# A change to a kernel

A Trainium2 kernel in Tile. Each change is traced through the code before it is run; then its result is given, and at the end why.

## The inputs

From the reference program:

~~~python
D_MODEL = 1024
BATCH = 1
SEQ = 2048
DEPTH = 1
GRID_W = 64
NA_W = D_MODEL // 2
NA_HEAD_DIM = 64
NA_HEADS = NA_W // NA_HEAD_DIM
NA_KH = 8
NA_KW = 16
ML_W = D_MODEL // 2
ML_HEADS = 4
ML_HEAD_DIM = ML_W // ML_HEADS
MIX_W = NA_W + ML_W
ML_CHUNK = 64
CONV_W = 5
EPS = 1e-6
IN_SPLITS = (NA_W,) * 4 + (ML_W,) * 5 + (ML_HEADS,) * 4
IN_W = 4 * NA_W + 5 * ML_W + 4 * ML_HEADS
kernel_name = 'hybrid_natten2d_bimlstm_block'
_drawn_inputs = setup_inputs
def setup_inputs(seed: int = 0) -> dict:
    key = jax.random.key(seed)
    ks = jax.random.split(key, 14)
    D = D_MODEL
    x = jax.random.normal(ks[0], (BATCH, SEQ, D), jnp.float32)
    c = jax.random.normal(ks[1], (BATCH, D), jnp.float32)
    w_ada = jax.random.normal(ks[2], (DEPTH, D, 3 * D), jnp.float32) * (0.5 * D ** -0.5)
    b_ada = jax.random.normal(ks[3], (DEPTH, 3 * D), jnp.float32) * 0.02
    norm_w = 1.0 + 0.1 * jax.random.normal(ks[4], (DEPTH, D), jnp.float32)
    w_in = jax.random.normal(ks[5], (DEPTH, D, IN_W), jnp.float32) * (D ** -0.5)
    n_main = 4 * NA_W + 5 * ML_W
    fgate_base = jnp.linspace(3.0, 6.0, ML_HEADS, dtype=jnp.float32)
    gk = jax.random.split(ks[6], 5)
    b_in = jnp.concatenate([
        0.02 * jax.random.normal(gk[0], (DEPTH, n_main), jnp.float32),
        0.1 * jax.random.normal(gk[1], (DEPTH, ML_HEADS), jnp.float32),
        fgate_base + 0.1 * jax.random.normal(gk[2], (DEPTH, ML_HEADS), jnp.float32),
        0.1 * jax.random.normal(gk[3], (DEPTH, ML_HEADS), jnp.float32),
        fgate_base + 0.1 * jax.random.normal(gk[4], (DEPTH, ML_HEADS), jnp.float32),
    ], axis=-1)
    conv_w = jax.random.normal(ks[7], (DEPTH, CONV_W, 2 * ML_W), jnp.float32) * (CONV_W ** -0.5)
    conv_b = 0.02 * jax.random.normal(ks[8], (DEPTH, 2 * ML_W), jnp.float32)
    rpb = 0.1 * jax.random.normal(ks[9], (DEPTH, NA_HEADS, 2 * NA_KH - 1, 2 * NA_KW - 1), jnp.float32)
    ml_norm_w = 1.0 + 0.1 * jax.random.normal(ks[10], (DEPTH, ML_W), jnp.float32)
    w_out = jax.random.normal(ks[11], (DEPTH, MIX_W, D), jnp.float32) * (MIX_W ** -0.5)
    final_norm_w = 1.0 + 0.1 * jax.random.normal(ks[12], (D,), jnp.float32)
    return {'x': x, 'c': c, 'w_ada': w_ada, 'b_ada': b_ada, 'norm_w': norm_w, 'w_in': w_in,
            'b_in': b_in, 'conv_w': conv_w, 'conv_b': conv_b, 'rpb': rpb, 'ml_norm_w': ml_norm_w,
            'w_out': w_out, 'final_norm_w': final_norm_w}
def setup_inputs(seed=0):
    import zlib
    import numpy as np
    out = dict(_drawn_inputs(seed))
    spreads = {}
    factors = {'b_ada': 3.871, 'norm_w': 2.874, 'conv_b': 49.926, 'rpb': 8.0, 'ml_norm_w': 3.844}
    for name, (base, spread) in spreads.items():
        noise = np.random.default_rng([zlib.crc32(name.encode()), seed]).standard_normal(out[name].shape)
        drawn = base * np.exp(spread * noise) if base else spread * noise
        out[name] = __import__('jax').numpy.asarray(drawn.astype(out[name].dtype))
    for name, factor in factors.items():
        out[name] = (out[name] * factor).astype(out[name].dtype)
    return out
~~~

## The kernel

This version passes the check below. Parts that the changes do not touch are left out, as marked.

~~~python
import itertools
from contextlib import ExitStack
import concourse.bass as bass
import concourse.tile as tile
from concourse import mybir
from concourse.masks import make_identity
F32 = mybir.dt.float32
F32R = mybir.dt.float32r
AF = mybir.ActivationFunctionType
ALU = mybir.AluOpType
PSUM = bass.MemoryType.PSUM
DRAM = bass.MemoryType.DRAM
P = 128
D = 1024
T = 2048
KT = D // P
NG = 4
GT = 512
# ... lines 19 to 47 left out
class Kernel:
# ... lines 49 to 73 left out
    def scratch(self):
# ... lines 75 to 83 left out
        self.d_wo = d.tile([KT, P, D], F32, name="d_wo")
# ... lines 85 to 91 left out
    def constants(self):
# ... lines 93 to 103 left out
        self.gT = c.tile([P, KT], F32, name="gT")
        self.shT = c.tile([P, KT], F32, name="shT")
# ... lines 106 to 113 left out
    def phase1(self):
# ... lines 115 to 119 left out
        self.hhi, self.hlo = [], []
# ... lines 121 to 130 left out
        for nm, pl in (("a", wa), ("b", wb)):
            self.wslot.append(tuple(pl.tile([P, KT, 272 if nm == "a" else 256], F32R, name=f"w{part}_{nm}") for part in ("hi", "lo")))
# ... lines 133 to 139 left out
        self.pp = self.pool(ps1a, "pp", bufs=4, space=PSUM)
        self.tp = self.pool(ps1a, "tp", bufs=3, space=PSUM)
        self.sp = self.pool(ps1a, "sp", bufs=1, space=PSUM)
# ... lines 143 to 156 left out
    def token_tiles(self, g):
        for part, held in (("hi", self.hhi), ("lo", self.hlo)):
            held.append(self.hpools[g].tile([P, KT, GT], F32R, tag=f"h{part}{g}", name=f"h{part}{g}"))
    def stage_tile(self, name):
        self.stages.reverse()
        return self.stages[1].tile([P, 1032], F32, tag="st", name=name).rearrange("p (o c) -> p o c", o=4)
    def load_w(self, blk, slot, halves=(0, 1)):
        for part in self.raw_w(blk, slot, halves):
            part()
    def raw_w(self, blk, slot, halves=(0, 1)):
        nc = self.nc
        hi, lo = self.wslot[slot]
        def part(half):
            raw = self.raw.tile([P, 4, 256], F32, tag=f"raw{half}", name=f"raw_{blk}_{half}")
            nc.sync.dma_start(raw, self.w_main[blk, :, 4 * half : 4 * half + 4, :])
            ks = slice(4 * half, 4 * half + 4)
            def run(eng=nc.gpsimd):
                nc.scalar.activation(hi[:, ks, :256], raw, AF.Copy)
                step = eng.tensor_tensor(lo[:, ks, :256], raw, hi[:, ks, :256].bitcast(F32), ALU.subtract)
                if blk > 2 and eng is nc.vector:
                    self.behind(step, self.evicted)
            return run
        return [part(half) for half in halves]
    def start(self, left):
        nc = self.nc
        ada_s = ExitStack()
        ada = self.pool(ada_s, "ada", bufs=1)
        xp = self.xpool
        cact = ada.tile([P, KT], F32, name="cact")
        bias = ada.tile([P, 24], F32, name="bada")
        nw = ada.tile([P, KT], F32, name="nw")
        xt, xs = {}, {}
        def load_x(tt):
            g, j = divmod(tt, 4)
            if g in (1, 2):
                if j == 0:
                    xs[g] = self.hpools[g + 1].tile([P, 4, D], F32, tag=f"hhi{g + 1}", name=f"xs_{g}")
                t = xs[g][:, j, :]
            else:
                t = xp.tile([P, D], F32, tag="x", bufs=4, name=f"x_{tt}")
            nc.sync.dma_start(t, self.x[tt * P : (tt + 1) * P, :])
            xt[tt] = t
        def square(tt, ssq):
            junk = xp.tile([P, D], mybir.dt.bfloat16, tag="junk", bufs=1, name=f"junk_{tt}")
            nc.scalar.activation(junk, xt[tt], AF.Square, accum_out=ssq[:, tt % 4 : tt % 4 + 1])
        def roots(tts, ssq):
            rst = xp.tile([P, 4], F32, tag="rst", bufs=2, name=f"rst_{tts[0]}")
            nc.vector.tensor_scalar(ssq, ssq, 1.0 / D, EPS, ALU.mult, ALU.add)
            self.rsqrt(xp, rst, ssq, f"x{tts[0]}")
            return rst
        def scale_x(tt, rst):
            r = rst[:, tt % 4 : tt % 4 + 1]
            if tt < 4:
                nc.scalar.activation(xt[tt], xt[tt], AF.Copy, scale=r)
            else:
                nc.vector.tensor_scalar(xt[tt], xt[tt], r, None, ALU.mult)
        def ada_load(e, kt):
            w = sums[e, kt] = ada.tile([P, 2, 256], F32, tag="wada", bufs=12, name=f"wada_{e}_{kt}")
            src = self.w_ada[kt * P : (kt + 1) * P, 0 : 2 * D].rearrange("p (a c) -> p a c", a=2)
            nc.sync.dma_start(w, src[:, :, e * 256 : (e + 1) * 256])
        def added(e, left, right):
            for j in range(4):
                left_tile = left[:, j // 2, (j % 2) * P : (j % 2 + 1) * P]
                groups[e] -= 1
                nc.tensor.matmul(mods[e][:, j : j + 1], left_tile, right, start=False, stop=groups[e] == 0)
        def opened(e):
            groups[e] = 4 * (1 + len(direct[e]))
            mods[e] = self.sp.tile([P, 4], F32, tag="sp", name=f"mod_{e}")
            nc.tensor.matmul(mods[e], self.ident, bias[:, 4 * e : 4 * e + 4], start=True, stop=False)
        def summed(e, kt):
            w, c = sums.pop((e, kt)), cact[:, kt : kt + 1]
            if kt in direct[e]:
                added(e, w, c)
            elif kt == 0:
                acc[e] = ada.tile([P, 2, 256], F32, tag="acc", bufs=2, name=f"acc_{e}")
                nc.vector.tensor_scalar(acc[e], w, c, None, ALU.mult)
            else:
                nc.vector.scalar_tensor_tensor(acc[e], w, c, acc[e], ALU.mult, ALU.add)
            next(stream, None)
        def total(e):
            added(e, acc.pop(e), self.ones[:, 0:1])
        def columns(e):
            ks, ps = slice(2 * e, 2 * e + 2), mods.pop(e)
            for j in range(2):
# ... lines 241 to 247 stand in the diff
            if k not in tps:
                tps[k] = self.tp.tile([P, GT], F32, tag="tp", name=f"tp_0_{k}")
            for tt in tts:
                nc.tensor.transpose(tps[k][:, tt * P : (tt + 1) * P], xt[tt][:, k * P : (k + 1) * P], self.ident)
        def first_h(k):
            hi = self.hhi[0][:, k, :]
            tp = tps.pop(k)
            h = xp.tile([P, GT], F32, tag="h", bufs=2, name=f"h_0_{k}")
            for dst in (hi, h):
                nc.scalar.activation(dst, tp, AF.Identity, bias=self.shT[:, k : k + 1], scale=self.gT[:, k : k + 1])
            return lambda: nc.vector.tensor_tensor(self.hlo[0][:, k, :], h, hi.bitcast(F32), ALU.subtract)
        def make_h(tiles, k):
            g, o = divmod(tiles[0], 4)
            n = len(tiles) * P
            tp = self.tp.tile([P, GT], F32, tag="tp", name=f"tp_{tiles[0]}_{k}")[:, :n]
            for j, tt in enumerate(tiles):
                nc.tensor.transpose(tp[:, j * P : (j + 1) * P], xt[tt][:, k * P : (k + 1) * P], self.ident)
            hi, lo = (part[g][:, k, o * P : o * P + n] for part in (self.hhi, self.hlo))
            nc.scalar.activation(hi, tp, AF.Identity, bias=self.shT[:, k : k + 1], scale=self.gT[:, k : k + 1])
            h = xp.tile([P, GT], F32, tag="h", bufs=2, name=f"h_{tiles[0]}_{k}")[:, :n]
            nc.vector.tensor_scalar(h, tp, self.gT[:, k : k + 1], self.shT[:, k : k + 1], ALU.mult, ALU.add)
            nc.gpsimd.tensor_tensor(lo, h, hi.bitcast(F32), ALU.subtract)
        four = [0, 1, 2, 3]
        raws = []
        def loads():
            for e in range(4):
                for kt in range(KT):
                    ada_load(e, kt)
                    yield
                if e == 1:
                    raws.extend(self.raw_w(0, 0, (1,)))
        stream = loads()
        nc.gpsimd.memset(self.big, BIG)
        nc.scalar.dma_start(cact, self.cT)
        for tt in four:
            load_x(tt)
        nc.scalar.activation(cact, cact, AF.Silu)
        nc.scalar.dma_start(bias, self.b_ada)
        nc.scalar.dma_start(nw, self.norm_w)
        raws.extend(self.raw_w(0, 0, (0,)))
        rg = xp.tile([P, KT, 16], F32, name="rg")
        nc.sync.dma_start(rg, self.w_gate)
        for _ in range(12):
            next(stream)
        hi, lo = self.wslot[0]
        ssq = xp.tile([P, 4], F32, tag="ssq", bufs=2, name="ssq")
        for tt in four:
            square(tt, ssq)
        rst = roots(four, ssq)
        dense = self.pp.tile([P, GT], F32, tag="pp", name="dense")
        for n in range(24):
            nc.tensor.matmul(dense[:, :240], self.ident, self.big, start=True, stop=True)
        opened(0)
        for kt in (0, 2):
            summed(0, kt)
        raws[0](nc.vector)
        nc.scalar.activation(hi[:, :, 256:], rg, AF.Copy)
        nc.vector.tensor_tensor(lo[:, :, 256:], rg, hi[:, :, 256:].bitcast(F32), ALU.subtract)
        def filler(n):
            for i in range(n):
                nc.tensor.matmul(dense[:, :256], hi[:, i % 4, :P], hi[:, i % 4, :256], start=True, stop=True)
        filler(8)
        for tt in four:
            scale_x(tt, rst)
        for kt in (4, 5, 6, 7):
            summed(0, kt)
        for tt in four:
            for k in range(2):
                turned(k, (tt,))
            if tt < 2:
                summed(0, 2 * tt + 1)
            filler(4)
        total(0)
        columns(0)
        turned(2)
        filler(6)
        first = self.vo_first(0)
        for e in range(4):
            k = 2 * e
            rest = [kt for kt in range(KT) if e < 3 and kt not in direct[e + 1]]
            early = [first_h(k), first_h(k + 1)]
            for n, kt in enumerate(rest):
                summed(e + 1, kt)
                if n in ((2, 4), (2, 4), (4, 6))[e]:
                    early.pop(0)()
                if e == 1 and n == 4:
                    raws[1](nc.vector)
            for fn in early:
                fn()
            if e == 2:
                for _ in stream:
                    pass
                parts = self.raw_w(1, 1)
                nc.sync.dma_start(self.bgate, self.b_row[0:1, 1536:1552].broadcast_to([P, 16]))
                self.load_bias(0)
                self.load_bias(1)
                parts[0](nc.vector)
            def finish():
# ... lines 346 to 358 stand in the diff
        for tt in range(4, 8):
            load_x(tt)
        parts[1]()
        ada_s.close()
        self.hpools[3] = self.pool(left, "ht3", bufs=1)
        for tt in range(8, 12):
            load_x(tt)
        self.small_loads()
        for tt in range(12, 16):
            load_x(tt)
        def next_h(tiles):
            yield
            yield
            for k in (0, 2):
                make_h(tiles, k)
                make_h(tiles, k + 1)
                yield
        def next_w():
            for part in self.raw_w(2, 0):
                yield
                part()
        fills = self.table_fills()
        self.chain = iter(())
        for g in range(NG):
            now = [4 * g + j for j in range(4)]
            tiles = [tt + 4 for tt in now] if g < NG - 1 else []
            ssq = xp.tile([P, 4], F32, tag="ssq", bufs=2, name=f"ssq_{g}") if tiles else None
            if g:
                for k, _ in enumerate(self.vo_first(g)):
                    if k < 3:
                        make_h(now, k + 5)
                    if k == 2:
                        self.flush()
                        next(fills, None)
                    if k >= 4 and tiles:
                        square(tiles[k - 4], ssq)
            else:
                for tt in tiles:
                    square(tt, ssq)
            self.vo_group(0, 0, g, True)
            if tiles:
                rst = roots(tiles, ssq)
                for tt in tiles:
                    scale_x(tt, rst)
            if tiles:
                if g:
                    self.token_tiles(g + 1)
                self.chain = next_h(tiles)
            else:
                self.load_bias(2)
                self.chain = next_w()
            self.vo_group(1, 1, g)
            for _ in self.chain:
                pass
            if tiles:
                make_h(tiles, 4)
            if g == 1:
                self.scale_bias()
            for _ in range(2 if g < NG - 1 else 0):
                next(fills, None)
        for _ in fills:
            pass
        self.flush()
    def gate_row(self, pool):
        nc = self.nc
        cact = pool.tile([P, KT], F32, name="cact2")
        nc.sync.dma_start(cact, self.cT)
        nc.scalar.activation(cact, cact, AF.Silu)
        acc = [self.dec_tile(pool, f"gsum_{j}") for j in range(2)]
        nc.sync.dma_start(self.d_fnw, self.fnw)
        parts = {}
        def load(kt):
            parts[kt] = [self.dec_tile(pool, f"ga_{kt}_{j}") for j in range(2)]
            for j, t in enumerate(parts[kt]):
                nc.sync.dma_start(t, self.w_ada[kt * P : (kt + 1) * P, 2 * D + j * GT : 2 * D + (j + 1) * GT])
        for kt in range(2):
            load(kt)
        yield
        for kt in range(KT):
            for j, t in enumerate(parts.pop(kt)):
                a = acc[j]
                if kt == 0:
                    step = nc.vector.tensor_scalar(a, t, cact[:, kt : kt + 1], None, ALU.mult)
                else:
                    step = nc.vector.scalar_tensor_tensor(a, t, cact[:, kt : kt + 1], a, ALU.mult, ALU.add)
                self.behind(step, self.evicted)
            if kt + 2 < KT:
                load(kt + 2)
            yield
        rows = [self.dec_tile(pool, f"grow_{j}")[0:1] for j in range(2)]
        for j, row in enumerate(rows):
            nc.sync.dma_start(row, self.b_gate[:, j * GT : (j + 1) * GT])
            ps = self.sp.tile([P, GT], F32, tag="sp", name=f"gp_{j}")
            nc.tensor.matmul(ps[0:1, :], self.ones[:, 0:1], acc[j], start=True, stop=True)
            yield
            nc.vector.tensor_add(row, row, ps[0:1, :])
            nc.sync.dma_start(self.d_gate[:, j * GT : (j + 1) * GT], row)
        yield
    def gate_both(self, pool):
        row = self.gate_row(pool)
        next(row)
        for n, _ in enumerate(self.gate_chain(pool, self.gates)):
            yield
            if n % 2:
                next(row, None)
        for _ in row:
            yield
    def dec_tile(self, pool, name):
        return pool.tile([P, GT], F32, tag="decs", bufs=6, name=name)
    def mm3(self, ps, lhi, llo, rhi, rlo):
        nc = self.nc
        for k in range(KT):
            nc.tensor.matmul(ps, lhi(k), rhi(k), start=(k == 0), stop=False)
            nc.tensor.matmul(ps, lhi(k), rlo(k), start=False, stop=False)
            self.mark = nc.tensor.matmul(ps, llo(k), rhi(k), start=False, stop=(k == KT - 1))
    def tok_tile(self, ps, slot, tt, width=256):
        g, o = divmod(tt, 4)
        hi, lo = slot
        self.mm3(
            ps,
            lambda k: self.hhi[g][:, k, o * P : (o + 1) * P],
            lambda k: self.hlo[g][:, k, o * P : (o + 1) * P],
            lambda k: hi[:, k, :width],
            lambda k: lo[:, k, :width],
        )
    def ch_tile(self, ps, slot, sub, g, patch=False):
        hi, lo = slot
        self.mm3(
            ps,
            lambda k: hi[:, k, sub * P : (sub + 1) * P],
            lambda k: lo[:, k, sub * P : (sub + 1) * P],
            lambda k: self.htok(self.hhi, g, k, patch),
            lambda k: self.htok(self.hlo, g, k, patch),
        )
    def htok(self, h, g, k, patch):
        return grid_rows(h[g][:, k, :]) if patch else h[g][:, k, :]
    def nav_group(self, blk, slot, g):
        nc = self.nc
        c0 = (blk - 4) * 256
        st = self.stage_tile(f"stv_{blk}_{g}")
        for o in range(4):
            ps = self.pp.tile([P, GT], F32, tag="pp", name=f"pv_{blk}_{g}_{o}")
            self.tok_tile(ps[:, :256], self.wslot[slot], 4 * g + o)
            self.evicted = nc.vector.tensor_add(st[:, o, :256], ps[:, :256], self.brows[blk % 2])
            next(self.chain, None)
            if o == 1:
                self.flush()
        dst = self.d_vna[g * GT : (g + 1) * GT, c0 : c0 + 256].rearrange("(o p) c -> p o c", p=P)
        self.defer(lambda: nc.sync.dma_start(dst, st[:, :, :256]))
    def load_bias(self, blk):
        self.nc.sync.dma_start(self.brows[blk % 2], self.b_row[0:1, 256 * blk : 256 * blk + 256].broadcast_to([P, 256]))
    def vo_first(self, g):
# ... lines 511 to 524 stand in the diff
        st = self.stage_tile(f"stvo_{h}_{g}")
        nc.gpsimd.memset(st[:, :, 128:129], 1.0)
        brow = self.brows[h % 2]
        width = 272 if h == 0 else 256
        for o in range(4):
            tt = 4 * g + o
            if first:
                ps = self.firsts[o]
            else:
                ps = self.pp.tile([P, GT], F32, tag="pp", name=f"pvo_{h}_{tt}")
                self.tok_tile(ps[:, :width], self.wslot[slot], tt, width)
            pair = st[:, o].rearrange("p (j c) -> p j c", j=2)[:, :, 0:128]
            self.evicted = nc.vector.tensor_add(pair, ps[:, 0:256].rearrange("p (j c) -> p j c", j=2), brow.rearrange("p (j c) -> p j c", j=2))
            if h == 0:
                nc.vector.tensor_add(self.gates[:, :, tt], ps[:, 256:272], self.bgate)
            next(self.chain, None)
            if o == 1:
                self.flush()
        nc.scalar.activation(st[:, :, 129:257], st[:, :, 129:257], AF.Sigmoid)
        dst = self.d_ck[h, 4 * g : 4 * g + 4, :, 128:385].rearrange("o p c -> p o c")
        self.defer(lambda: nc.sync.dma_start(dst, st[:, :, 0:257]))
    def tables_begin(self, pool):
        nc = self.nc
        r = pool.tile([NH * 15, 31], F32, name="rneg")
        nc.sync.dma_start(r, self.rpb.rearrange("h a b -> (h a) b"))
        nc.vector.tensor_scalar(r, r, -1.0, None, ALU.mult)
        nc.sync.dma_start(self.d_rneg.rearrange("h a b -> (h a) b"), r)
        for e in self.d_e:
            n = e.shape[-1] * 15 // 2
            dst = e.rearrange("h c a k -> (h c) (a k)").rearrange("p (j n) -> p j n", j=2)
            nc.sync.dma_start(dst, self.big[:, :n].unsqueeze(1).broadcast_to([P, 2, n]))
    def tables_columns(self, ct):
        nc = self.nc
        c0 = (0, 16, 48)[ct]
        k0 = (0, 8, 40)[ct]
        for i in range(16):
            c = c0 + i
            start = min(max(c - 8, 0), GRID_W - 16)
            dx = start - c + 15
            nc.sync.dma_start(self.d_e[ct][:, i, :, start - k0 : start - k0 + 16], self.d_rneg[:, :, dx : dx + 16])
    def table_fills(self):
        nc = self.nc
        for ct in range(3):
            for rt in range(3):
                t = self.d_t[rt][ct]
                n = t.shape[-1]
                dst = t.rearrange("h q k -> (h q k)").rearrange("(p j k) -> p j k", p=P, j=16)
                nc.sync.dma_start(dst, self.big[:, : n // 2].unsqueeze(1).broadcast_to([P, 16, n // 2]))
                yield
    def tables_rows(self, ct, rt):
        nc = self.nc
        nk = (24, 32, 24)[ct]
        pr = (0, 1, 3)[rt]
        t = self.d_t[rt][ct]
        for r in range(8):
            row = 8 * pr + r
            start = min(max(row - 4, 0), ROWS - 8)
            dy = start - row + 7
            j0 = (start - PR_R0[pr]) * nk
            nc.sync.dma_start(
                t[:, r * 16 : (r + 1) * 16, j0 : j0 + 8 * nk],
                self.d_e[ct][:, :, dy : dy + 8, :].rearrange("h c a k -> h c (a k)"),
            )
    def tok_blocks(self, chain_pool):
        self.wide = chain_pool.tile([P, 2 * D], F32, name="wide")
        self.chain = itertools.chain(self.gate_both(chain_pool), self.decays(chain_pool))
        order = [2, 3, 4, 5]
        next(self.chain)
        self.tables_begin(chain_pool)
        for n, blk in enumerate(order):
            parts = self.raw_w(blk + 1, (blk + 1) % 2)
            if blk < 5:
                self.load_bias(blk + 1)
            for g in range(NG):
                if blk < 4:
                    self.vo_group(blk, blk % 2, g)
                else:
                    self.nav_group(blk, blk % 2, g)
                if g in (1, 2):
                    parts[g - 1](self.nc.vector)
# ... lines 605 to 609 left out
    def gate_chain(self, pool, gates):
# ... lines 611 to 617 left out
        def transposed(src, name):
            ps = self.sp.tile([P, GT], F32, tag="sp", name=f"ps_{name}")
# ... lines 620 to 639 left out
        fw, bw = slice(0, 64), slice(64, 128)
# ... lines 641 to 649 left out
        for j, src in enumerate((b, ml)):
            nc.vector.tensor_copy(ends[fw, j : j + 1], src[fw, CH - 1 : CH])
            nc.vector.tensor_copy(ends[bw, j : j + 1], src[bw, 0:1])
        ps = self.sp.tile([P, GT], F32, tag="sp", name="ps_ends")
# ... lines 654 to 656 left out
        line = lambda i, n: self.wide[0:1, i * CH : (i + n) * CH]
# ... lines 658 to 678 left out
        ps2 = self.sp.tile([P, GT], F32, tag="sp", name="ps_cols")
# ... lines 680 to 704 left out
        for i, (name, src) in enumerate((("g", g), ("w", w_r), ("inter", in_r), ("guard", gu_r))):
# ... lines 706 to 709 left out
    def decays(self, pool):
# ... lines 711 to 716 left out
        tiles = {}
# ... lines 718 to 734 left out
        for n in range(len(groups) + 3):
            for step, fn in ((3, raised), (2, masked), (0, load)):
                if 0 <= n - step < len(groups):
                    fn(n - step)
            yield
    def gated_out(self, pool):
# ... lines 741 to 743 left out
        halves = [(k, slice(j * GT, (j + 1) * GT)) for k in range(KT) for j in range(2)]
        raws = {}
        def load(n):
            k, cs = halves[n]
            raws[n] = pool.tile([P, GT], F32, tag="wraw", bufs=2, name=f"wraw_{n}")
# ... lines 749 to 752 left out
        for n, (k, cs) in enumerate(halves):
# ... lines 754 to 760 left out
    def conv_blocks(self, pool):
# ... lines 762 to 765 left out
        for i, (blk, kind, pair) in enumerate(order):
# ... lines 767 to 775 left out
            for sub in range(2):
                ct = 2 * pair + sub
                bias = self.bcol[:, (12 if kind == "q" else 16) + ct : (13 if kind == "q" else 17) + ct]
                for g in range(NG):
                    ps = self.pp.tile([P, GT], F32, tag="pp", name=f"pc_{blk}_{sub}_{g}")
                    self.ch_tile(ps, self.wslot[slot], sub, g)
                    last, u = u if g else None, pool.tile([P, GT + 4], F32, tag="u", bufs=4, name=f"u_{blk}_{sub}_{g}")
                    nc.scalar.activation(u[:, 2 : GT + 2], ps, AF.Identity, bias=bias)
                    if g == 0:
                        nc.vector.memset(u[:, 0:2], 0.0)
                    else:
                        nc.vector.tensor_copy(u[:, 0:2], last[:, GT : GT + 2])
                        nc.vector.tensor_copy(last[:, GT + 2 : GT + 4], u[:, 2:4])
                    if g == NG - 1:
                        nc.vector.memset(u[:, GT + 2 : GT + 4], 0.0)
# ... lines 791 to 805 left out
    def conv_group(self, pool, u, kind, ct, g):
        nc = self.nc
        yield
        acc = pool.tile([P, GT], F32, tag="acc", bufs=5, name=f"acc_{kind}_{ct}_{g}")
        cc = ct + (0 if kind == "q" else 4)
        for j in range(5):
            src, w = u[:, j : GT + j], self.cw[:, cc, j : j + 1]
# ... lines 813 to 825 left out
        ps = self.tp.tile([P, GT], F32, tag="tp", name=f"kt_{ct}_{g}")
# ... lines 827 to 832 left out
    def nq_load(self, i, s):
        nc = self.nc
        raw = self.raw.tile([P, 4, 256], F32, tag="raw0", name=f"rawq_{i}").rearrange("p a b -> p (a b)").rearrange("p (k c) -> p k c", k=KT)
        src = self.w_main[10 + s // 2].rearrange("p k c -> p (k c)")[:, (s % 2) * D : (s % 2 + 1) * D]
        nc.sync.dma_start(raw, src.rearrange("p (k c) -> p k c", k=KT))
        return i, s, raw
    def nq_split(self, i, s, raw):
        nc = self.nc
        hi, lo = self.wslot[0]
        cs = slice((i % 2) * P, (i % 2 + 1) * P)
        if s < 12:
            nc.scalar.activation(hi[:, :, cs], raw, AF.Copy)
            nc.gpsimd.tensor_tensor(lo[:, :, cs], raw, hi[:, :, cs].bitcast(F32), ALU.subtract)
        else:
            nc.scalar.activation(hi[:, :, cs], raw, AF.Copy, scale=-0.125)
            nc.vector.scalar_tensor_tensor(lo[:, :, cs], raw, -0.125, hi[:, :, cs].bitcast(F32), ALU.mult, ALU.subtract)
    def nq_gen(self):
# ... lines 850 to 852 left out
        turns = [(s, both) for s in (0, 1, 2, 3)] + [(s, upper) for s in (4, 5, 6, 7, 8, 9, 10, 11, 12, 14, 13, 15)]
        turns += [(s, lower) for s in (8, 9, 10, 11, 4, 5, 6, 7)]
        turns += [(15, (1, 0)), (14, (1, 0)), (13, (1,)), (12, (1, 0)), (13, (0,))]
        order = [(i, s, g) for i, (s, gs) in enumerate(turns) for g in gs]
        needs = [i for i, (s, gs) in enumerate(turns) if i == 1 or i > 1 and s != turns[i - 2][0]]
        raw = self.nq_load(needs[0], turns[needs[0]][0])
        late, parity = [], False
        for i, s, g in order:
# ... lines 861 to 865 left out
            ps = self.pp.tile([P, GT], F32, tag="pp", name=f"pq_{s}_{g}")
            for k in range(KT):
                w1, w2 = whi[:, k, off : off + P], wlo[:, k, off : off + P]
                for n, (w, h) in enumerate(((w1, self.hhi), (w1, self.hlo), (w2, self.hhi))):
                    self.mark = nc.tensor.matmul(patch_ps(ps) if patch else ps, w, self.htok(h, g, k, patch), start=(k == 0 and n == 0), stop=(k == KT - 1 and n == 2))
# ... lines 871 to 873 left out
                    if i == len(turns) - 1 and k % 2 and n == 2:
                        self.lastload(k // 2)
                    if k == 2 and n == 0:
                        if needs and needs[0] == i + 1:
                            needs.pop(0)
                            self.nq_split(*raw)
                            if needs:
                                raw = self.nq_load(needs[0], turns[needs[0]][0])
                    if k < KT - 1 or n < 2:
                        yield
            if kind == "k" and g in lower:
                hv, lv = (self.kk[ct][:, e * T + g * GT : e * T + (g + 1) * GT] for e in range(2))
# ... lines 886 to 901 left out
            else:
                nc.scalar.activation(hv, ps, AF.Identity, bias=bias)
                nc.vector.scalar_tensor_tensor(lv, ps, bias, hv.bitcast(F32), ALU.add, ALU.subtract)
                for e, part in enumerate((hv, lv)):
# ... lines 906 to 908 left out
                    else:
                        dst = self.d_kna[e, ct * P : (ct + 1) * P, g * GT : (g + 1) * GT].rearrange("p (a q) -> p a q", a=4)
# ... lines 911 to 928 left out
    def phase1b(self, left, right):
# ... lines 930 to 934 left out
        self.pp = self.pool(pps, "pp2", bufs=2, space=PSUM)
        self.ms = self.pool(self.pss, "ms", bufs=1, space=PSUM)
        self.fill, self.left, self.queue = self.nq_gen(), 16 * NG * KT * 3, []
# ... lines 938 to 942 left out
        self.norms, self.turns, self.ends, self.stores = [], [], [], []
# ... lines 944 to 951 left out
        for j, (steps, cur) in enumerate(passes):
# ... lines 953 to 960 left out
    def close(self):
        self.last_z()
        while self.norms or self.turns or self.ends or self.stores:
# ... lines 964 to 969 left out
    def kk_jobs(self):
        flat = lambda t: t.rearrange("p a b -> p (a b)")
        self.kk = [flat(t) for g in (3, 2) for t in (self.hhi[g], self.hlo[g])]
# ... lines 973 to 976 left out
    def behind(self, step, other):
        order = mybir.DependencyInfo(mybir.DependencyClass.NoSync, mybir.DependencyReason.DATA)
        self.tc.add_manual_dep(step.ins, other.ins.name, order, reason="order alone")
# ... lines 980 to 983 left out
    def close_step(self):
# ... lines 985 to 988 left out
        while self.turns:
            self.turns.pop(0)()
# ... lines 991 to 995 left out
    def ml_pass1(self, ml, h):
        nc = self.nc
        self.st = [[None] * NC for _ in range(2)]
        tiles, sides = {}, {}
# ... lines 1000 to 1020 left out
        for k, c in enumerate(order):
# ... lines 1022 to 1026 left out
            kt = tiles.pop(k)[:, 0:128]
            for d, w in sorted(sides[k].items()):
                nc.tensor.matmul(dc[:, d, :129], kt, w, start=True, stop=True)
# ... lines 1030 to 1042 left out
        for part in (range(NC // 2, NC - 4), range(NC - 4, NC - 1)):
            self.flush(2)
            self.close_step()
            for i in part:
                for d, c in enumerate((i, NC - 1 - i)):
# ... lines 1048 to 1050 left out
    def ml_pass2(self, ml, h):
# ... lines 1052 to 1123 left out
        def normalise(c):
# ... lines 1125 to 1130 left out
            self.turns.append(lambda: turn(c))
        def turn(c):
# ... lines 1133 to 1138 left out
        def end(c, ps):
            gi, o = divmod(c, 4)
            ts = slice(o * 32, (o + 1) * 32)
            nc.vector.scalar_tensor_tensor(zt[gi][:, :, ts], ps.rearrange("p (a q) -> p a q", a=4), self.mlw[:, h : h + 1], zt[gi][:, :, ts], ALU.mult, ALU.mult)
# ... lines 1143 to 1190 left out
    def phase2(self):
# ... lines 1192 to 1194 left out
        wohi = [flat(self.hhi[g])[:, k * D : (k + 1) * D] for g in (0, 1) for k in range(4)]
        wolo = [flat(self.hlo[g])[:, k * D : (k + 1) * D] for g in (0, 1) for k in range(4)]
# ... lines 1197 to 1201 left out
        pos = {b: i for i, b in enumerate(patches)}
        b0, last_b = patches[0], patches[-1]
        after = dict(zip(patches, patches[1:]))
# ... lines 1205 to 1257 left out
        def load_x(b):
            pr, pc = divmod(b, 4)
            src = xg[8 * pr : 8 * pr + 8, 16 * pc : 16 * pc + 16, :]
            if b == last_b:
                L[b]["x"] = [p.tile([P, 512], F32, tag="v", bufs=6, name=f"xr_{b}_{i}") for i in range(2)]
                for i, x in enumerate(L[b]["x"]):
# ... lines 1264 to 1271 left out
        for u, (b, ct) in enumerate(units):
# ... lines 1273 to 1289 left out
        def scores(pair):
            made = {}
            for u in pair:
# ... lines 1293 to 1295 left out
                rs = slice(PR_R0[pr], PR_R0[pr] + nr)
                cs = slice(PC_C0[pc], PC_C0[pc] + nkc)
                keys = [kk[ct][:, e * T : (e + 1) * T].rearrange("p (r c) -> p r c", c=GRID_W)[:, rs, cs] for e in range(2)]
                made[u] = [pS.tile([P, 512], F32, tag="pS", name=f"pS_{u}_{j}")[:, :nk] for j in range(2)]
                for n, (e, f) in enumerate(((0, 0), (1, 0), (0, 1))):
                    for j, ps in enumerate(made[u]):
                        js = slice(j * HD, (j + 1) * HD)
                        o = ps.rearrange("p (r c) -> p r c", c=nkc)
                        nc.tensor.matmul(o, q[js, e, c, :], keys[f][js], start=(n == 0), stop=(n == 2))
            for u in pair:
# ... lines 1306 to 1308 left out
                for j, ps in enumerate(made[u]):
# ... lines 1310 to 1324 left out
        def turned(u, j):
            pr, pc, nr, nkc, nk, rpc, nch = geo[units[u][0]]
            cs = rpc * nkc
            ps = pT.tile([P, 4, P], F32, tag="pT", name=f"pT_{u}_{j}")
            for i in range(nch):
                nc.tensor.transpose(ps[:cs, i, :], U[u][j][:, i * cs : (i + 1) * cs], self.ident)
            t = p.tile([P, 4, P], F32, tag="pt", bufs=4, name=f"pt_{u}_{j}")
            nc.scalar.activation(t[:cs, :nch, :], ps[:cs, :nch, :], AF.Copy)
            U[u][j] = t
# ... lines 1334 to 1356 left out
        def mix_low(b, half):
            split.add((b, half))
            hi, lo = (part[:, 4 * half : 4 * half + 4, :] for part in mix_parts(b))
            nc.vector.tensor_tensor(lo, mix_source(b, half), hi.bitcast(F32), ALU.subtract)
        def outproj(b):
            lb = L[b]
            hi, lo = mix_parts(b)
            end = b not in after
            pieces = [slice(0, 512), slice(512, 768), slice(768, 1024)] if end else [slice(0, 512), slice(512, 1024)]
# ... lines 1366 to 1372 left out
            for i, ks in parts:
# ... lines 1374 to 1376 left out
                    ys[i] = self.pp.tile([P, 512], F32, tag="pp", name=f"y_{b}_{i}")[:, : cs.stop - cs.start]
# ... lines 1378 to 1381 left out
                for k in ks:
                    for n, (m, w) in enumerate(((hi, wohi), (hi, wolo), (lo, wohi))):
# ... lines 1384 to 1439 left out
        pbuf = [few.tile([P, 512], F32, tag=tag, bufs=bufs, name=f"pbuf_{i}") for i, (tag, bufs) in enumerate((("hm", 2), ("hm", 2), ("zt", 1)))]
# ... lines 1441 to 1475 left out
        def step():
# ... lines 1477 to 1487 left out
        def slot(m):
# ... lines 1489 to 1503 left out
            if not new:
                mixed(b, 1)
                mixed(b, 0)
                for _ in range(2):
                    self.pump(12)
                    finish()
                    step()
                return
            fills = [8, 7, 7, 7, 7] if m < 3 else [6, 5, 5, 4, 4]
            for n in range(-1, 4):
                if n >= 0:
                    turned(new[n // 2], n % 2)
                    if n % 2:
                        step()
# ... lines 1518 to 1552 left out
def layout(inputs):
# ... lines 1554 to 1564 left out
    w3 = w_in.reshape(KT, P, -1).transpose(1, 0, 2)
    def block(n):
        w = w3[:, :, blocks[n]]
        return w if n < 10 else w.reshape(P, KT, 2, P).transpose(0, 2, 1, 3).reshape(P, KT, 2 * P)
    got = {
        "x": a["x"][0],
        "cT": a["c"][0].reshape(KT, P).T,
        "w_ada": a["w_ada"][0],
        "b_ada": a["b_ada"][0].reshape(24, P)[[8 * (j % 4 // 2) + j // 4 * 2 + j % 2 for j in range(16)] + list(range(16, 24))].T,
        "norm_w": a["norm_w"][0].reshape(KT, P).T,
# ... lines 1575 to 1583 left out
        "w_out": a["w_out"][0].reshape(KT, P, D).transpose(1, 0, 2),
# ... lines 1585 to 1587 left out
def kernel(**inputs):
# ... lines 1589 to 1600 left out
    for i, (shape, dtype) in enumerate(_OUTS):
# ... lines 1602 to 1607 left out
~~~

## The check

Each version is built for the chip and then run in the instruction-level simulator with its race detector on. The run must end, and the outputs must be finite and agree with the reference within bounds. A version can fail by a data race, a semaphore race, a deadlock, NaN or inf, wrong values, a read of memory that it has not written, or a refusal by the build. The simulator fills memory that was never written with NaN and refuses most reads of bytes that still belong to an earlier tile. Tile gives a tile its slot at its first write; tiles of one tag take their slots in the order in which the code first writes them, while other ready work may be reordered; a deadlock over slots is found when the kernel is built.

## Change 1, to the kernel above

~~~diff
--- before.py
+++ after.py
@@ -241,7 +241,7 @@
                 k = slice(2 * e + j, 2 * e + j + 1)
                 nc.scalar.activation(self.gT[:, k], ps[:, 2 + j : 3 + j], AF.Identity, bias=nw[:, k], scale=nw[:, k])
             nc.scalar.activation(self.shT[:, ks], ps[:, 0:2], AF.Copy)
-        direct = {0: (1, 3), 1: (1,), 2: (1,), 3: (1,)}
+        direct = {0: (1, 3), 1: (1,), 2: (1,), 3: ()}
         sums, acc, groups = {}, {}, {}
         tps, mods = {}, {}
         def turned(k, tts=(0, 1, 2, 3)):
@@ -346,13 +346,19 @@
                 total(e + 1)
                 columns(e + 1)
             next(first)
-            if k + 3 < KT:
+            if k + 3 < KT and e < 2:
                 turned(k + 3)
             if e < 3:
                 opened(e + 1)
-                summed(e + 1, direct[e + 1][0])
-            if e < 3:
+                for kt in direct[e + 1]:
+                    summed(e + 1, kt)
+                if e == 0:
+                    filler(7)
                 finish()
+                if e == 0:
+                    filler(8)
+            if e == 2:
+                turned(k + 3)
             next(first)
             if k + 4 < KT:
                 turned(k + 4)
@@ -511,14 +517,12 @@
         hi, lo = self.wslot[0]
         self.firsts = [self.pp.tile([P, GT], F32, tag="pp", name=f"pvo_0_{4 * g + o}") for o in range(4)]
         for k in range(KT):
-            for o, ps in enumerate(self.firsts):
-                ts = slice(o * P, (o + 1) * P)
-                a = self.hhi[g][:, k, ts]
-                for n, w in enumerate((hi, lo)):
-                    self.nc.tensor.matmul(ps[:, :272], a, w[:, k, :], start=(k == 0 and n == 0), stop=False)
-            for o, ps in enumerate(self.firsts):
-                b = self.hlo[g][:, k, o * P : (o + 1) * P]
-                self.nc.tensor.matmul(ps[:, :272], b, hi[:, k, :], start=False, stop=(k == KT - 1))
+            turns = [((o, 0), (o, 1)) for o in range(4)] + [((o, 2),) for o in range(4)]
+            if k == KT - 1:
+                turns = [((o, 0), (o, 1), (o, 2)) for o in range(4)]
+            for o, n in (step for turn in turns for step in turn):
+                h = (self.hhi, self.hhi, self.hlo)[n][g][:, k, o * P : (o + 1) * P]
+                self.nc.tensor.matmul(self.firsts[o][:, :272], h, (hi, lo, hi)[n][:, k, :], start=(k == 0 and n == 0), stop=(k == KT - 1 and n == 2))
             yield
     def vo_group(self, h, slot, g, first=None):
         nc = self.nc
~~~

### Trace

1. The diff, hunk by hunk.
- Hunk 1: `direct[3]` goes from `(1,)` to `()`. It touches `groups[3]`, `acc[3]`, the `wada` tiles and `mods[3]` (tag "sp", one bank).
- Hunk 2: `turned(k + 3)` moves after `finish()` for e=2 (tag "tp", 3 slots). `summed(e + 1, direct[e + 1][0])` becomes a loop. `filler(7)` and `filler(8)` are added at e=0; they write `dense` (tag "pp", 4 slots) and read `hi` of wslot 0.
- Hunk 3: `vo_first` issues the same matmuls from a list of turns. At k=7 it finishes each token tile before the next. Tag "pp", four banks.

2. Empty `direct[3]`: does anything still index it? The old `direct[e + 1][0]` is gone; `for kt in direct[e + 1]` makes no trip at e=2. `opened(3)` sets `groups[3] = 4 * (1 + 0) = 4` and issues the ident matmul with `start=True, stop=False` over columns 0..3. `total(3)` calls `added`, which counts 3, 2, 1, 0, so the fourth matmul has `stop=True`. The first matmul of the group clears the bank's bits and then sets its four columns. The Trainium skill's PSUM page says that a matmul without the first flag adds where the bit is set, so each column gets bias plus sum. The group closes.

3. Does `acc[3]` hold all eight terms? At e=2, `rest = [kt for kt in range(KT) if e < 3 and kt not in direct[e + 1]]` is 0..7. kt=0 takes `elif kt == 0` and writes `acc[3]` by `tensor_scalar`; kt=1..7 add to it. kt=1, formerly added on PE, is now added here once. The sum is the same up to fp32 rounding. `acc` has `bufs=2`: at that time acc[2] was popped in `finish()` of e=1 and read by PE there, and acc[1] earlier, so a slot comes free without needing e=3 work.

4. Are `sums[(3, kt)]` present when popped? Twelve loads come first, (0,0) to (1,3). Each `summed` draws one more. Eight calls for e=0 reach 20 loads. In the e=0 trip 7 + 1 calls reach 28, that is through (3,3). In the e=1 trip the first four calls reach 32. Every (3, kt) exists before e=2 begins. `wada` has 12 slots; after 20 consumed tiles at most 12 are live at load 32, and tiles for e=1 and e=2 are freed by work that depends on no e=3 load. `raws.extend` runs when the generator resumes after (1,7), which is within the e=0 trip, before `raws[1](nc.vector)` at e=1, n=4.

5. Early pops: for e=2 the positions are (4, 6); `rest` now has 8 entries, so n reaches both, and `for fn in early` then runs an empty list. For e=3 `rest` is empty, so the three-entry tuple is not indexed with 3; both lambdas run in the later loop. So `hlo[0][:, 6]` and `[:, 7]` are written before the `next(first)` calls that read them.

6. Moved `turned`: which tps exist at each `first_h`? Before the loop 0, 1, 2 are turned. e=0 pops 0 and 1, then turns 3 and 4. e=1 pops 2 and 3, turns 5 and 6. e=2 pops 4 and 5, turns 7 after `finish()`; k+4=8 turns none. e=3 pops 6 and 7. No tile is missing or made twice, and at most three are live. `finish()` for e=2 needs acc[3] from VectorE and the one "sp" bank, already freed when `columns(2)` read it; neither waits on tp 7. `first_h(6)` and `first_h(7)` come after `columns(3)`, which writes gT and shT columns 6 and 7. That order is kept.

7. The new fillers: which operands? `filler` writes `dense[:, :256]` and reads `hi[:, i % 4, :P]` and `hi[:, i % 4, :256]`, so k is 0..3 only. `raws[0](nc.vector)` wrote that half before the first `filler(8)`. `raws[1]`, at e=1, writes `hi[:, 4:8, :256]`, and follows in program order. Shapes are 128 by 256 in F32R, as in the existing fillers. Nothing reads `dense`, so its values cannot reach an output.

8. The lifetime of `dense`: can it deadlock? Tag "pp" has 4 slots. `dense` takes one at its first write. `vo_first(0)` starts at the first `next(first)` of e=0, so `firsts[0]`, `firsts[1]`, `firsts[2]` take the other three, and `firsts[3]` must have the slot of `dense`. In the earlier code the last access of `dense` came before that `next(first)`; now 15 matmuls into it come later in the code. A release depends on all accessors, so `firsts[3]` waits for those 15 matmuls.

In strict code order on PE this would be a cycle: the write of `firsts[3]` stands before the fillers. The stated rule, though, fixes only the order of first writes within a tag; other ready work may be reordered. A filler is not a first write of anything, and `dense` is already first in its tag.

9. So is each filler ready without `firsts[3]`? Its inputs are `hi` half 0, written by ScalarE from `raw_0_0`, and earlier writes to `dense`. No filler reads `firsts`, `mods`, `acc` or a tp tile. The `finish()` between the two groups adds no data edge to them. All 15 can therefore be placed while the `firsts[3]` matmul is held. Then `dense` is released and `firsts[3]` follows on the same engine.

Does any other chain close it? `opened(1)`, `added(1, ...)` and `turned(3)` use "sp" and "tp", and none needs "pp". The raws at e=1 write half 1, which no filler reads, and no filler waits for them. The cycle does not close, provided that the scheduler passes over the held matmul, as the rule says.

10. The slot handover itself: `firsts[3]` begins with `start=(k == 0 and n == 0)`, which clears the bank's bits, so filler data is overwritten over all 272 columns written. Both users are TensorE, and the PSUM page says its matmuls complete in program order. Later vector reads of `firsts[3]` see only its own group.

11. `vo_first`: for k=0, turns give (0,0),(0,1),…,(3,0),(3,1), then (0,2)…(3,2): the old order. k=3 is the same with `start=False`. For k=7 the order is (0,0),(0,1),(0,2),(1,0)…(3,2). `(self.hhi, self.hhi, self.hlo)[n][g]` with `(hi, lo, hi)[n]` gives hi·hi, hi·lo, lo·hi, the old three products. `stop` is true only at k=7, n=2, the last of each group. Each o has its own bank, so one group's start does not clear another's bits. For g>0, `make_h(now, k + 5)` at k=0..2 still precedes k=5..7. Eight yields remain, matching two `next(first)` calls in each of four trips.

12. Weighing. The arithmetic, counts and PSUM groups hold. The riskiest new access is the late `filler` write to `dense` while `firsts[3]` awaits its slot. It is closed by `nc.tensor.matmul(dense[:, :256], hi[:, i % 4, :P], ...)`, which needs nothing from `firsts`, so it can go ahead. The remaining danger is a slot deadlock at build if the held matmul blocks PE. The forecast is a pass.

Verdict before the run: it passes the check (chance of passing: 73 in 100).

### Result

The version deadlocked.

~~~text
DeadlockException: Deadlock detected!
Tile pvo_0_3_372 (needed by I-379, InstMatmult from kernel.py::525) is waiting for a slot of tag 'pp' of pool 'pp' (bufs=4); all of that tag's slots are held by dense_219, pvo_0_0_369, pvo_0_1_370, pvo_0_2_371.
Tile wada_3_6_451 (needed by I-452, InstDMACopy from kernel.py::216) is waiting for a slot of tag 'wada' of pool 'ada' (bufs=12); all of that tag's slots are held by wada_1_1_191, wada_2_1_281, wada_2_4_347, wada_2_5_350, wada_2_6_353, wada_2_7_357, wada_3_0_360, wada_3_1_364, wada_3_2_367, wada_3_3_396, wada_3_4_445, wada_3_5_448.
If the tiles on a line above must be live at the same time, raise bufs= for their tag or give some of them another tag.
  line 1608, in kernel: with _tile.TileContext(nc) as tc:
~~~

## Trying a fix

Step 8 found this cycle: `pvo_0_3_372`, written by I-379, waits while `dense_219`, `pvo_0_0_369`, `pvo_0_1_370` and `pvo_0_2_371` hold `pp` (bufs=4). The `wada` line follows: `wada_1_1_191` likewise awaits TensorE work placed after I-379. The late fillers need a target outside `pp`.

~~~diff
--- before.py
+++ after.py
@@ -354,4 +354,5 @@
                     summed(e + 1, kt)
                 if e == 0:
+                    dense = self.tp.tile([P, GT], F32, tag="tp", name="dense_tp")
                     filler(7)
                 finish()
~~~

`filler` looks `dense` up when called, so both late runs write `dense_tp`, and the old tile's last use is before `firsts[3]`. In `tp`, tiles 2, 3 and `dense_tp` fill three slots; tile 4 is first written after `filler(8)`, so that slot is free by then. `dense_tp` itself needs only a slot left by tile 0 or 1, both read by `first_h`. PSUM stays at eight banks. A second fault hidden in the moved `turned` remains a small risk. Chance of passing: 90 in 100.

The patched version passed the check.

The run confirms that moving both late filler calls to `dense_tp` removes the slot cycle at the build and that the outputs agree; the patched version was not run on a chip. The patch cures the fault. It gives up one `tp` slot until `filler(8)` ends, so `turned(4)` cannot take that slot earlier. Issuing both calls before the first `next(first)` should also do, but would lose their place around `finish()`. No run tested the change's hunks alone.

## Why change 1 failed

The rule is Tile's release per tile: a slot comes free after the last accessor of its tile, wherever the code places that accessor. Where the engine's order is fixed, as under `manual_schedule`, a later use on the same engine, placed behind a first write that waits for the slot, thus keeps the slot from that write. Before the change `filler(6)`, the last filler call, preceded the first `next(first)`, so the release of `dense` never depended on work behind the fourth `pvo` tile.

On a chip. The build stops while the instructions are being ordered, so no program exists and nothing reaches a chip.

The trace in hindsight. Step 8 found the cycle, then step 9 dismissed it: "All 15 can therefore be placed while the `firsts[3]` matmul is held." Ready work may be reordered, but not past a first write blocked on its own engine where `manual_schedule` fixes that engine's order, as it does around `start` in this kernel. Step 12 repeats the error when it says of the late `filler` write that "it can go ahead". The patched version leaves both calls where the change put them and gives them another tile, which bears out that the fault was the late use of a `pp` tile, and that their place does no harm once they write a `tp` tile.

Step 4 does not notice that `wada_1_1` is freed by a matmul behind the first write of `firsts[3]`. It also misplaces `raws.extend`: the generator passes (1,7) on its 17th draw, at `summed(0, 6)`, before the e=0 trip and not within it. That slip is harmless. The arithmetic of steps 2, 3, 5 and 11 stands.

To carry over. When a change adds later uses of a tile, list its tag's slots and check whether another tile of that tag that needs this tile's slot is first written between the old last use and the new one. The slots can lock where the new use stands behind that first write on the same engine and the engine's order is fixed, as under `manual_schedule`, or where it depends on that write; there, do not count on the scheduler to lift the later uses past the blocked write.
